# Forget-gate, stick-breaking and latent attention followed by a PEER expert layer

A Trainium2 kernel in Tile, and a series of changes to it. Each change is traced through the code, then its result is given.

The kernel takes 512 tokens of width 1024 through two attention parts and a PEER feed-forward part, with the residual kept in `xres` up to the PEER part. Weights stream through the two-slot tiles of `strm`. They are split into a high and a low F32R half, and `mm3` multiplies them as three matmuls into PSUM, whose banks carry the tags "mm", "s", "pt", "av" and "mi". ScalarE runs the activations, VectorE the element-wise work and scans, and GpSimd the masks, powers and some adds. `weave` interleaves the written order of an attention generator with that of a projection generator, so that the tensor engine has work while softmax steps run. Tile derives the semaphores and slot waits from the tile accesses, and the peer part is written under `tc.manual_schedule()`.

## The inputs

The reference program's inputs, by name, type and shape:

~~~text
x: float32 [1, 512, 1024]
meta_tokens: float32 [16, 1024]
norm_g: float32 [1, 1024]
w_in: float32 [1, 1024, 5128]
b_forget: float32 [1, 8]
pool_w: float32 [1, 4, 128, 128]
pool_scale: float32 [1, 512]
w_up_pool: float32 [1, 512, 1024]
w_up_attn: float32 [1, 512, 1024]
w_out: float32 [1, 1024, 1024]
final_norm_g: float32 [1024]
positions_2: int32 [1, 512]
attn_norm_2: float32 [1, 1024]
w_in_2: float32 [1, 1024, 2208]
cq_norm_2: float32 [1, 384]
w_uq_2: float32 [1, 384, 768]
ckv_norm_2: float32 [1, 256]
w_ukv_2: float32 [1, 256, 1024]
q_norm_2: float32 [1, 96]
k_norm_2: float32 [1, 96]
sb_out_norm_2: float32 [1, 512]
mla_out_norm_2: float32 [1, 512]
w_o_2: float32 [1, 1024, 1024]
ffn_norm_2: float32 [1, 1024]
peer_w_q_2: float32 [1, 1024, 2048]
peer_sub_keys_2: float32 [1, 2, 8, 128, 128]
peer_u_2: float32 [1, 16384, 1024]
peer_v_2: float32 [1, 16384, 1024]
~~~

## The kernel

This version passes the check below. Parts that the changes do not touch are left out, as marked.

~~~python
import math
from contextlib import ExitStack
import numpy as np
import concourse.bass as bass
import concourse.tile as tile
from concourse import mybir
from concourse._compat import with_exitstack
F32 = mybir.dt.float32
F32R = mybir.dt.float32r
BF16 = mybir.dt.bfloat16
I32 = mybir.dt.int32
F16 = mybir.dt.float16
U32 = mybir.dt.uint32
AF = mybir.ActivationFunctionType
OP = mybir.AluOpType
AX = mybir.AxisListType
PSUM = bass.MemoryType.PSUM
T = 512
TT = 4
D = 1024
KD = 8
NM = 16
H = 8
NX = 10
NAHEAD = 16 + NX
NEG = -1.0e30
EPS = 1e-6
INV_FREQ = [float(np.float32(1.0) / np.float32(10000.0 ** (j * 2.0 / 32.0))) for j in range(16)]
GN = {}
# ... lines 30 to 33 left out
NGAIN = _o
ROWS = {}
# ... lines 36 to 39 left out
def run_all(*gens):
    gens = [g for g in gens if g is not None]
    while gens:
        for g in list(gens):
            try:
                next(g)
            except StopIteration:
                gens.remove(g)
def drain(g):
    for _ in g:
        pass
@with_exitstack
def hybrid_mla_peer_kernel(ctx: ExitStack, tc: tile.TileContext, x, meta, gains, rows, bforget, wf, w1v, w1u, poolw,
                           wup, wout, pos, w2v, w2u, wcq, wckv, wuq, wukv, wo, wpq, skT, uT, peer_u, peer_v, out, stop=None):
    nc = tc.nc
    V, S, G, PE = nc.vector, nc.scalar, nc.gpsimd, nc.tensor
    glob = ctx.enter_context(tc.tile_pool(name="glob", bufs=1))
    scr = ctx.enter_context(tc.tile_pool(name="scr", bufs=1, space=bass.MemoryType.DRAM))
    px = ctx.enter_context(tc.tile_pool(name="px", bufs=1, side="right"))
    strm_stack = ctx.enter_context(ExitStack())
    strm = strm_stack.enter_context(tc.tile_pool(name="strm", bufs=2, side="right"))
    small = ctx.enter_context(tc.tile_pool(name="small", bufs=4))
    ps = ctx.enter_context(tc.tile_pool(name="ps", bufs=1, space=PSUM))
    man = ctx.enter_context(ExitStack())
    def bank(tag, bufs):
        return ps.tile([128, 512], F32, name=tag, tag=tag, bufs=bufs)
    def mm_bank():
        return bank("mm", 2)
    ident = glob.tile([128, 128], F32, name="ident")
    gain = glob.tile([128, NGAIN], F32, name="gain")
    mhalf = glob.tile([128, 8], F32, name="mhalf")
    bf_t = glob.tile([8, 1], F32, name="bf_t")
    xres = px.tile([128, TT, D], F32, name="xres", tag="xres")
    pA = ctx.enter_context(tc.tile_pool(name="pA", bufs=1))
    strmB = ctx.enter_context(ExitStack())
    pB = strmB.enter_context(tc.tile_pool(name="pB", bufs=1))
    def tA(shape, name, dt=F32, tag=None):
        return pA.tile(shape, dt, name=name, tag=tag)
    def tB(shape, name, dt=F32, tag=None):
        return pB.tile(shape, dt, name=name, tag=tag, bufs=2 if tag == "sc" else 1)
    G.memset(ident, 1.0)
    G.affine_select(ident, ident, pattern=[[1, 128]], compare_op=OP.is_equal, fill=0.0, base=0, channel_multiplier=-1)
    G.memset(mhalf, -0.5)
    identb, mask_c, mask_s, mask_k = [pB.tile([128, 128], BF16, name=n) for n in ("identb", "mask_c", "mask_s", "mask_k")]
    junkb = pB.tile([128, D], BF16, name="junkb")
# ... lines 85 to 92 left out
    def load_next():
        i = st["load"]
        if i < len(stream):
            n = stream[i].shape[1]
            r = strm.tile([128, 2048], F32, name="wraw", tag="wraw")
# ... lines 98 to 100 left out
    def split_next():
        i = st["split"]
        if i < len(stream):
            r, n = raws.pop(i)
            hi = strm.tile([128, 2048], F32R, name="whi", tag="whi")
            lo = strm.tile([128, 2048], F32R, name="wlo", tag="wlo")
# ... lines 107 to 110 left out
    def unit(k, n):
        i = st["use"]
        st["use"] += 1
        while st["split"] <= i:
            split_next()
            load_next()
# ... lines 117 to 119 left out
    def ahead():
        if st["split"] <= st["use"]:
            split_next()
            load_next()
    def mm3(o, L, R, start, stop):
        PE.matmul(o, L[0], R[0], start=start, stop=False)
        PE.matmul(o, L[0], R[1], start=False, stop=False)
        PE.matmul(o, L[1], R[0], start=False, stop=stop)
    def split_evac(hi, lo, src):
        S.activation(hi, src, AF.Copy)
        V.tensor_tensor(lo, src, hi.bitcast(F32), op=OP.subtract)
    def row_of(dst, name, eng=None):
        o, w = ROWS[name]
        (eng or nc.scalar).dma_start(dst, rows[:, o:o + w].to_broadcast([dst.shape[0], w]))
    def rstd_from_ss(ss, n, p=128, cols=1):
        t = small.tile([128, 8], F32, name="rs_t", tag="rs_t")
        r = small.tile([128, 8], F32, name="rs_r", tag="rs_r")
        V.tensor_scalar(t[:p, :cols], ss, 1.0 / n, EPS, op0=OP.mult, op1=OP.add)
        G.tensor_tensor(r[:p, :cols], t[:p, :cols], mhalf[:p, :cols], op=OP.pow)
        return r[:p, :cols]
    def col_of(pool, src, n, p=128):
        ss = small.tile([128, 1], F32, name="ss", tag="ss")
        S.activation(junkb[:p, :n], src, AF.Square, accum_out=ss[:p])
        return rstd_from_ss(ss[:p], n, p)
    def sel_of(pair, k, sl):
        return (pair[0][:, k, sl], pair[1][:, k, sl])
    def tok(tt):
        return slice(tt * 128, (tt + 1) * 128)
    def t_tile(u, m, rhs, nk, n=512, o=None):
        o = mm_bank() if o is None else o
        for k in range(nk):
            mm3(o[:, :n], sel_of(u, k, slice(m * 128, (m + 1) * 128)), rhs(k), k == 0, k == nk - 1)
        return o
    def mm_group(o, lhs, u, nk, k0=0, total=None):
        total = nk if total is None else total
        for k in range(nk):
            mm3(o, lhs(k0 + k), (u[0][:, k, :], u[1][:, k, :]), k0 + k == 0, k0 + k == total - 1)
    def tr_tile(src, cols, name="mm", bufs=2):
        b = bank(name, bufs)
        for i, c in enumerate(cols):
            PE.transpose(b[:, tok(i)], src[:, c * 128:(c + 1) * 128], ident)
        return b
    def tail(out_tile, a, b, c, tr, ev, after):
# ... lines 163 to 170 left out
        after(2); after(3)
    def weave(main, fill, rate):
        due = 0.0
        for _ in main:
            due += rate
            while due >= 1.0:
                next(fill, None)
                due -= 1.0
        for _ in fill:
            pass
    def tok_proj(lhs, add, last):
        for n in range(2):
            acc = [bank("s", 2), bank("pt", 2), bank("s", 2), bank("pt", 2)]
            for kc in range(2):
                u = unit(4, 512)
                def one(tt, u=u, kc=kc, acc=acc):
                    mm_group(acc[tt][:, :], lambda k: lhs(k, tok(tt)), u, 4, 4 * kc, 8)
                if n == 1 and kc == 1:
                    last(one, acc)
                    return
                for tt in range(TT):
# ... lines 192 to 194 left out
                    if kc == 1:
                        add(tt, acc[tt])
                if kc == 0 and n == 0:
                    yield
    with ExitStack() as c1:
        pH = c1.enter_context(tc.tile_pool(name="pH", bufs=1))
        p1 = c1.enter_context(tc.tile_pool(name="p1", bufs=1))
        def t1(shape, name, dt=F32, tag=None, bufs=None):
            return p1.tile(shape, dt, name=name, tag=tag or name, bufs=bufs)
# ... lines 204 to 224 left out
        hT = (pH.tile([128, 8, T], F32R, name="hT_hi", tag="hT_hi"), pH.tile([128, 8, T], F32R, name="hT_lo", tag="hT_lo"))
# ... lines 226 to 228 left out
        def late_consts():
            G.memset(identb, 1.0)
            G.affine_select(identb, identb, pattern=[[1, 128]], compare_op=OP.is_equal, fill=0.0, base=0, channel_multiplier=-1)
            G.memset(mask_c, 0.0)
            G.affine_select(mask_c, mask_c, pattern=[[-1, 128]], compare_op=OP.is_ge, fill=NEG, base=0, channel_multiplier=1)
            G.memset(mask_s, 0.0)
            G.affine_select(mask_s, mask_s, pattern=[[-1, 128]], compare_op=OP.is_gt, fill=NEG, base=0, channel_multiplier=1)
            G.memset(mask_k, 0.0)
            G.memset(mask_k[0:64, 64:128], NEG)
# ... lines 238 to 243 left out
        def n1_scale(tt):
            r = col_of(p1, xv[:, tt, :], D)
            V.scalar_tensor_tensor(xv[:, tt, :], xv[:, tt, :], r, g1row, op0=OP.mult, op1=OP.mult)
        def n1_t(tt):
            for kk in range(2):
                b = tr_tile(xv[:, tt, :], range(4 * kk, 4 * kk + 4))
                sl = (slice(None), slice(4 * kk, 4 * kk + 4), tok(tt))
                split_evac(hT[0][sl], hT[1][sl], b.rearrange("p (k t) -> p k t", k=4))
        def v_tile(tt, kc):
            if kc == 0:
                bk[tt] = bank("s" if tt % 2 else "pt", 2)
            mm_group(bk[tt][:, :], lambda k: sel_of(hT, k, tok(tt)), uv[kc], 4, 4 * kc, 8)
            if kc == 1:
                S.copy(vt[:, tt, :], bk[tt])
# ... lines 258 to 274 left out
        G.memset(bmask, 1.0)
        G.affine_select(bmask, bmask, pattern=[[-16, 4]], compare_op=OP.is_ge, fill=0.0, base=0, channel_multiplier=1)
        G.affine_select(bmask, bmask, pattern=[[16, 4]], compare_op=OP.is_ge, fill=0.0, base=15, channel_multiplier=-1)
        late_consts()
        v_tile(3, 0)
# ... lines 280 to 284 left out
        G.memset(sel, 1.0)
        G.affine_select(sel, sel, pattern=[[1, 8], [0, 128]], compare_op=OP.is_equal, fill=0.0, base=0, channel_multiplier=-1)
        S.activation(wf2[0], wf_t, AF.Copy)
        V.tensor_tensor(wf2[1], wf_t, wf2[0].bitcast(F32), op=OP.subtract)
# ... lines 289 to 304 left out
        def meta_v():
            o = mm_bank()
            PE.matmul(o[:64, :], eye2, vm, start=True, stop=True)
            V.tensor_tensor(vblk.rearrange("p u (h d) -> p u h d", h=4), o[:64, :].rearrange("p (u h d) -> p u h d", u=2, h=4),
                            bmask.unsqueeze(1).unsqueeze(3).to_broadcast([64, 2, 4, 64]), op=OP.mult)
# ... lines 310 to 316 left out
        def meta_b(key, dst):
            o2 = mm_bank()
            r2 = mres.pop(key)
            for m in range(2):
                PE.matmul(o2[:, m * 16:(m + 1) * 16], r2[:, m * 128:(m + 1) * 128], eye2[:, :16], start=True, stop=True)
            V.tensor_copy(dst, o2[:, :32].rearrange("p (m t) -> p m t", m=2))
        acc = [bank("s", 2), bank("pt", 2), bank("s", 2), bank("pt", 2)]
        for kc in range(2):
            u = unit(4, 512)
            for tt in range(TT):
                mm_group(acc[tt][:, :], lambda k: sel_of(hT, k, tok(tt)), u, 4, 4 * kc, 8)
                if tt == 0:
                    ahead()
                    if kc == 0:
                        meta_v()
                if kc == 1:
                    th = t1([128, 512], "th", bufs=2)
                    last_tanh = S.activation(th, acc[tt], AF.Tanh, scale=0.5)
                    V.scalar_tensor_tensor(zz[:, tt, :], th, 1.0, acc[tt], op0=OP.add, op1=OP.mult)
        bq, bm = mm_bank(), mm_bank()
        for k in range(KD):
            mm3(bq[:8, :], sel_of(wf2, k, slice(0, 8)), hx(k), k == 0, k == KD - 1)
        for k in range(KD):
            PE.matmul(bm[:8, :32], wf2[0][:, k, :], hL[:, k, :], start=(k == 0), stop=False)
            PE.matmul(bm[:8, :16], wf2[1][:, k, :], hL[:, k, 0:16], start=False, stop=(k == KD - 1))
        fz = t1([8, 528], "fz", tag="ws", bufs=2)
        fa = t1([8, 528], "fa", tag="ws", bufs=2)
        C = t1([8, 528], "C")
        with tc.issue_after(last_tanh.ins):
            S.preload_act_table_set("natural_log_exp_and_others")
        V.tensor_scalar(fz[:, 0:16], bm[:8, :16], bf_t, None, op0=OP.add)
        V.tensor_tensor(fz[:, 0:16], fz[:, 0:16], bm[:8, 16:32], op=OP.add)
        V.tensor_scalar(fz[:, 16:528], bq[:8, :], bf_t, None, op0=OP.add)
        S.activation(fa, fz, AF.Abs)
        S.activation(fa, fa, AF.Exp, scale=-1.0)
        S.activation(fa, fa, AF.Ln, bias=1.0)
        V.tensor_scalar(fz, fz, -1.0, 0.0, op0=OP.mult, op1=OP.max)
        V.tensor_tensor_scan(C, fz, fa, 0.0, op0=OP.add, op1=OP.add)
        one8 = t1([8, 128], "one8")
        G.memset(one8, 1.0)
        Cd = t1([8, 8, 16], "Cd")
        V.tensor_tensor(Cd, C[:, 0:16].unsqueeze(1).to_broadcast([8, 8, 16]), sel[:, :, 0:16], op=OP.mult)
        qT = qk[:, :4 * T].rearrange("p (m t) -> p m t", m=4)
        kT = qk[:, 4 * T:].rearrange("p (m t) -> p m t", m=4)
        for uu in range(2):
            u = unit(8, 256)
            for m in range(2):
                o = t_tile(u, m, hx, 8)
                if m == 0:
                    ahead()
                S.activation(qT[:, 2 * uu + m, :], o, AF.Copy, scale=0.125)
        cb = tA([128, 8, 528], "cb", tag="cb")
        for h in range(H):
# ... lines 370 to 385 left out
        def half_tile(u, m, rhs, o, part, nk=8):
            for k in range(part * nk // 2, (part + 1) * nk // 2):
                mm3(o, sel_of(u, k, slice(m * 128, (m + 1) * 128)), rhs(k), k == 0, k == nk - 1)
        def fill1():
            for uu in range(2):
                u = unit(8, 256)
                meta_a("u", u)
                for m in range(2):
                    o = mm_bank()
                    half_tile(u, m, hx, o, 0)
                    yield
                    half_tile(u, m, hx, o, 1)
                    if m == 0:
                        ahead()
                        meta_b("u", ut[:, 2 * uu:2 * uu + 2, 0:16])
                    S.activation(ut[:, 2 * uu + m, 16:528], o, AF.Copy)
                    yield
            meta_scores()
            psc = t1([128, 4], "psc")
            V.tensor_scalar(psc, gain[:, GN["pscale"]:GN["pscale"] + 4], 0.5, None, op0=OP.mult)
            for g in range(4):
                w = 2
                cur = ut[:, g, :]
                ws = t1([128, 528], "ws", bufs=2)
                G.tensor_tensor(ws[:, 1:528], cur[:, 1:528], cur[:, 0:527], op=OP.add)
                lo = 1
                while w < 2 << g:
                    w2 = t1([128, 528], "ws", bufs=2)
                    G.tensor_tensor(w2[:, lo + w:528], ws[:, lo + w:528], ws[:, lo:528 - w], op=OP.add)
                    lo += w
                    w *= 2
                    ws = w2
                pl = t1([128, 512], "pl", bufs=1)
                V.scalar_tensor_tensor(pl, ws[:, 16:528], 1.0 / w, cur[:, 16:528], op0=OP.mult, op1=OP.subtract)
                if g % 2 == 0:
                    u = unit(8, 256)
                o = mm_bank()
                half_tile(u, g % 2, hx, o, 0)
                yield
                half_tile(u, g % 2, hx, o, 1)
                if g % 2 == 0:
                    ahead()
                zp = t1([128, 512], "th", bufs=2)
                S.activation(zp, o, AF.Tanh, scale=0.5)
                V.scalar_tensor_tensor(zp, zp, 1.0, o, op0=OP.add, op1=OP.mult)
                o3 = mm_bank()
                PE.matmul(o3, pw[:, g, :], pl, start=True, stop=True)
                V.scalar_tensor_tensor(ut[:, g, 16:528], o3, psc[:, g:g + 1], zp, op0=OP.mult, op1=OP.mult)
                yield
            for uu in range(4):
                u = unit(8, 256)
                for m in range(2):
                    o = mm_bank()
                    half_tile(u, m, hx, o, 0)
                    yield
                    half_tile(u, m, hx, o, 1)
                    if m == 0:
                        ahead()
                    S.activation(tg[:, 2 * uu + m, :], o, AF.Tanh, scale=0.5)
                    yield
        scs, sums = {}, {}
# ... lines 447 to 459 left out
        def att_a(qt, g):
            n = 128 * (qt + 1)
            sc = tB([128, 4, 528], "sc", tag="sc")
            sm = small.tile([128, 4], F32, name="sum1", tag="sum1")
            scs[qt, g], sums[qt, g] = sc, sm
            mn2 = small.tile([128, 4], F32, name="mn2", tag="mn2")
# ... lines 466 to 468 left out
            for hh in range(4):
# ... lines 470 to 475 left out
                V.tensor_tensor_reduce(sc[:, hh, n0:16 + n], s[:, :w], cb[:, h, n0:16 + n], -1.0,
                                       mnm[:, h:h + 1] if qt == 3 else big, op0=OP.add, op1=OP.min,
                                       accum_out=mn2[:, hh:hh + 1])
                S.activation(sc[:, hh, 0:16 + n], sc[:, hh, 0:16 + n], AF.Exp, scale=-1.0,
                             bias=mn2[:, hh:hh + 1], accum_out=sm[:, hh:hh + 1])
                yield
        def att_b(qt, g):
# ... lines 483 to 490 left out
            rs = small.tile([128, 4], F32, name="rs1", tag="rs1")
# ... lines 492 to 510 left out
            yield
        def attention1():
            steps = [(qt, g) for qt in range(4) for g in range(2)]
            prev = None
            for s in steps + [None]:
                ga = att_a(*s) if s else iter(())
                gb = att_b(*prev) if prev else iter(())
                done = 0
                while done < 2:
                    done = 0
                    for gg in (ga, gb):
                        try:
                            next(gg)
                            yield
                        except StopIteration:
                            done += 1
                prev = s
        weave(attention1(), fill1(), 0.38)
        ya = tA([128, 2, 4, T], "ya", F32R, tag="qk")
        ga_t = tA([128, 8, T], "ga_t", tag="cb")
        frow = tB([128, 4, 528], "frow", tag="sc").rearrange("p a b -> p (a b)")[:, :D]
        n2row = tB([128, 4, 528], "n2row", tag="sc").rearrange("p a b -> p (a b)")[:, :D]
        row_of(frow, "final")
        row_of(n2row, "norm2")
        for uu in range(4):
            u = unit(8, 256)
            for m in range(2):
                o = t_tile(u, m, hx, 8)
                if m == 0:
                    ahead()
                S.activation(ga_t[:, 2 * uu + m, :], o, AF.Tanh, scale=0.5)
            c = uu
            b = bank("s" if c % 2 else "pt", 2)
            for tt in range(TT):
                PE.transpose(b[:, tok(tt)], zz[:, tt, c * 128:(c + 1) * 128], ident)
# ... lines 546 to 549 left out
        mg = (pH.tile([128, 8, T], F32R, name="mg_hi", tag="hT_hi"), pH.tile([128, 8, T], F32R, name="mg_lo", tag="hT_lo"))
        ypx = lambda k: (yp[:, 0, k, :], yp[:, 1, k, :])
        yax = lambda k: (ya[:, 0, k, :], ya[:, 1, k, :])
        for uu in range(4):
# ... lines 554 to 556 left out
            for m in range(2):
# ... lines 558 to 560 left out
                if m == 0:
                    ahead()
                m1 = t1([128, 512], "th", bufs=2)
                m2 = t1([128, 512], "pts", bufs=2)
                V.scalar_tensor_tensor(m2, ga_t[:, d, :], 1.0, o2, op0=OP.add, op1=OP.mult)
                V.scalar_tensor_tensor(m1, tg[:, d, :], 1.0, o, op0=OP.add, op1=OP.mult)
                G.tensor_tensor(m1, m1, m2, op=OP.add)
                S.activation(mg[0][:, d, :], m1, AF.Copy, scale=0.5)
                V.scalar_tensor_tensor(mg[1][:, d, :], m1, 0.5, mg[0][:, d, :].bitcast(F32), op0=OP.mult, op1=OP.subtract)
        for tt in range(TT):
# ... lines 571 to 574 left out
        rr = glob.tile([128, TT, 2], F32, name="rr")
        ssq = {tt: small.tile([128, 2, 2], F32, name="ssq", tag="ssq") for tt in range(TT)}
        def add_half(tt, n, a):
            d = xres[:, tt, n * 512:(n + 1) * 512]
            V.tensor_tensor(d, d, a, op=OP.add)
            S.activation(junkb[:, :512], d, AF.Square, accum_out=ssq[tt][:, n, 0:1])
            V.tensor_tensor(d, d, frow[:, n * 512:(n + 1) * 512], op=OP.mult)
            S.activation(junkb[:, :512], d, AF.Square, accum_out=ssq[tt][:, n, 1:2])
        uv2 = []
        def last1(one, acc):
            bks = {}
            def b_(tt):
                s2 = small.tile([128, 2], F32, name="s2", tag="s2")
                p2_ = small.tile([128, 2], F32, name="pp", tag="pp")
# ... lines 589 to 593 left out
            def c_(tt):
                for n in range(2):
                    sl = slice(n * 512, (n + 1) * 512)
                    V.scalar_tensor_tensor(xs[:, tt, sl], xres[:, tt, sl], rr[:, tt, 1:2], n2row[:, sl],
                                           op0=OP.mult, op1=OP.mult)
            def tr_(tt):
                names = (("mm", 2), ("mm", 2)) if tt % 2 == 0 else (("av", 1), ("mi", 1))
                bks[tt] = [tr_tile(xs[:, tt, :], range(4 * kk, 4 * kk + 4), *names[kk]) for kk in range(2)]
            def ev_(tt):
                for kk in range(2):
                    sl = (slice(None), slice(4 * kk, 4 * kk + 4), tok(tt))
                    split_evac(h2[0][sl], h2[1][sl], bks[tt][kk].rearrange("p (k t) -> p k t", k=4))
            vacc = []
            def after(tt):
# ... lines 608 to 616 left out
                for t in range(TT):
# ... lines 618 to 620 left out
                    S.copy(sv[:, t, :], vacc[t])
            tail(one, lambda tt: add_half(tt, 1, acc[tt]), b_, c_, tr_, ev_, after)
        for _ in tok_proj(lambda k, sl: sel_of(mg, k, sl), lambda tt, a: add_half(tt, 0, a), last1):
            pass
        for tt in range(TT):
            S.activation(xres[:, tt, :], xres[:, tt, :], AF.Copy, scale=rr[:, tt, 0:1])
    if stop == 1:
        for tt in range(TT):
            nc.sync.dma_start(out[tok(tt), :], xres[:, tt, :])
        return
    with ExitStack() as c2:
        p2 = c2.enter_context(tc.tile_pool(name="p2", bufs=1))
        def t2(shape, name, dt=F32, tag=None, bufs=None):
            return p2.tile(shape, dt, name=name, tag=tag or name, bufs=bufs)
# ... lines 635 to 637 left out
        def sqk_half(dst, scl, us, m, part, live):
            if part == 0:
                live["o"] = mm_bank()
            o = live["o"]
            for k in range(4 * part, 4 * part + 4):
                mm3(o, sel_of(us, k, slice((m % 2) * 128, (m % 2 + 1) * 128)), hx(k), k == 0, k == KD - 1)
            if part == 1:
                S.activation(dst[:, m, :], o, AF.Copy, scale=scl)
        posi = t2([128, TT], "posi", I32)
        nc.scalar.dma_start(posi, pos)
# ... lines 648 to 661 left out
        V.tensor_tensor(ang, posf.unsqueeze(2).to_broadcast([128, TT, 16]),
                        invf.unsqueeze(1).to_broadcast([128, TT, 16]), op=OP.mult)
        cs = t2([128, 2, TT, 16], "cs")
        rn = t2([128, TT, 16], "rn")
        C1, C2 = 6.28125, 0.0019350051879882812
        C3 = 2.0 * math.pi - C1 - C2
        MAGIC = 12582912.0
        for w in range(2):
            d = cs[:, w]
            V.tensor_scalar(rn, ang, 1.0 / (2.0 * math.pi), 0.25 if w == 0 else 0.0, op0=OP.mult, op1=OP.add)
            V.tensor_scalar(rn, rn, MAGIC, MAGIC, op0=OP.add, op1=OP.subtract)
            V.scalar_tensor_tensor(d, rn, -C1, ang, op0=OP.mult, op1=OP.add)
            V.scalar_tensor_tensor(d, rn, -C2, d, op0=OP.mult, op1=OP.add)
            V.scalar_tensor_tensor(d, rn, -C3, d, op0=OP.mult, op1=OP.add)
            if w == 0:
                V.tensor_scalar(d, d, math.pi / 2.0, None, op0=OP.add)
            V.tensor_scalar(d, d, 3.1415925, -3.1415925, op0=OP.min, op1=OP.max)
            last_sin = S.activation(d, d, AF.Sin)
        V.tensor_scalar(mrow[:, 0:96], mrow[:, 0:96], 96.0 ** -0.5, None, op0=OP.mult)
        with tc.issue_after(last_sin.ins):
            S.preload_act_table_set("natural_log_exp_and_others")
        for part in range(2):
            sqk_half(sk, 1.0, usk, 0, part, live)
        ready = {0}
        def heads_qk():
            uq_, uk_ = usq, usk
            for m in range(1, 4):
                if m == 2:
                    uq_ = unit(8, 256)
                for part in range(2):
                    sqk_half(sq, 0.125, uq_, m, part, live)
                    if part == 1 and m == 1:
                        ahead()
                    yield
                if m == 2:
                    uk_ = unit(8, 256)
                for part in range(2):
                    sqk_half(sk, 1.0, uk_, m, part, live)
                    if part == 1:
                        ready.add(m)
                        if m == 1:
                            ahead()
                    yield
            ahead()
# ... lines 706 to 726 left out
        def prep():
# ... lines 728 to 777 left out
            def q_norm(tt):
                q = cn["qn", tt]
                ss8 = small.tile([128, 8], F32, name="ss8", tag="ss8")
# ... lines 781 to 803 left out
            def k_norm(tt):
                kn = cn["kn", tt]
                ss8 = small.tile([128, 8], F32, name="ss8", tag="ss8")
# ... lines 807 to 814 left out
            def heads_T(which, tt, hg):
                if which not in mqk:
                    mqk[which] = tA([96, 8, T], "m" + which, tag="qk" if which == "qn" else "vz")
                src, dst = cn[which, tt], mqk[which]
# ... lines 819 to 881 left out
        def z_bank(i):
            return bank("mi", 1) if i % 3 == 2 else bank("s", 2)
        def z_bank4(i):
            return (mm_bank if i % 2 else lambda: bank("s", 2))()
        def segs(step):
            c, r_ = 0, []
            for h, qt in step:
                n = 128 * (qt + 1)
                r_.append((h, qt, c, n))
                c += n
            return r_, c
        def a_T(i, f, step, pts):
            sg, w = segs(step)
            pt = bank("pt", 2)
            for c in range(0, w, 128):
                PE.transpose(pt[:, c:c + 128], f[:, c:c + 128], ident)
            pts[i] = t2([128, 512], "pts", bufs=2)
            (S.copy if i % 2 else V.tensor_copy)(pts[i][:, :w], pt[:, :w])
        def a_V(i, step, pts, src, av, col):
            for h, qt, c, n in segs(step)[0]:
                for j in range(qt + 1):
                    PE.matmul(av[:, col(h, qt):col(h, qt) + 64], pts[i][:, c + j * 128:c + (j + 1) * 128],
                              src[:, j, h * 64:(h + 1) * 64], start=(j == 0), stop=(j == qt))
            pts.pop(i)
        def sb_attention(fill):
            steps = []
            for m in range(4):
                a, b = 2 * m, 2 * m + 1
                steps += [((a, 0), (a, 2)), ((b, 0), (b, 2)), ((a, 1),), ((b, 1),), ((a, 3),), ((b, 3),)]
            n_ = len(steps)
            zs, es, ms, fs, pts, avs = {}, {}, {}, {}, {}, {}
            def scores(i):
                while i // 6 not in ready:
                    next(fill)
                z = zs[i] = z_bank(i)
                for h, qt, c, n in segs(steps[i])[0]:
                    pr = slice(64 * (h % 2), 64 * (h % 2) + 64)
                    PE.matmul(z[:, c:c + n], sq[pr, h // 2, tok(qt)], sk[pr, h // 2, 0:n], start=True, stop=False)
                    PE.matmul(z[:, c + n - 128:c + n], identb, mask_s, start=False, stop=True)
            scores(0)
            for i in range(n_ + 3):
                if i + 1 < n_:
                    scores(i + 1)
                if i < n_:
                    w = segs(steps[i])[1]
                    es[i] = t2([128, 512], "sbe", bufs=2)
                    ms[i] = t2([128, 512], "sbm", bufs=2)
                    S.activation(es[i][:, :w], zs[i][:, :w], AF.Abs)
                    V.tensor_scalar(ms[i][:, :w], zs[i][:, :w], 0.0, None, op0=OP.max)
                    S.activation(es[i][:, :w], es[i][:, :w], AF.Exp, scale=-1.0)
                yield
                if 0 <= i - 1 < n_:
                    p = i - 1
                    sg, w = segs(steps[p])
                    f = fs[p] = t2([128, 512], "sbf", bufs=3)
                    for h, qt, c, n in sg:
                        rv_ = slice(c + n - 1, c - 1 if c else None, -1)
                        V.tensor_tensor_scan(f[:, rv_], ms[p][:, rv_], es[p][:, rv_], 0.0, op0=OP.add, op1=OP.add)
                    V.tensor_tensor(f[:, :w], zs[p][:, :w], f[:, :w], op=OP.subtract)
                    zs.pop(p), es.pop(p), ms.pop(p)
                if i < n_:
                    w = segs(steps[i])[1]
                    S.activation(es[i][:, :w], es[i][:, :w], AF.Ln, bias=1.0)
                if 0 <= i - 2 < n_:
                    a_T(i - 2, fs.pop(i - 2), steps[i - 2], pts)
                yield
                if 0 <= i - 1 < n_:
                    w = segs(steps[i - 1])[1]
                    S.activation(fs[i - 1][:, :w], fs[i - 1][:, :w], AF.Exp)
                if 0 <= i - 3 < n_:
                    m = (i - 3) // 6
                    if m not in avs:
                        avs[m] = bank("av", 1)
                    a_V(i - 3, steps[i - 3], pts, sv, avs[m], lambda h, qt: qt * 128 + (h % 2) * 64)
                    if (i - 3) % 6 == 5:
                        V.tensor_copy(sso[:, :, m * 128:(m + 1) * 128], avs.pop(m).rearrange("p (t d) -> p t d", t=4))
                yield
        def fill2():
            yield from heads_qk()
            yield from prep()
        fill = fill2()
        weave(sb_attention(fill), fill, 0.8)
        mqT, mkT = mqk["qn"], mqk["kn"]
        rows2 = t2([128, 2, D], "rows2", tag="ck")
        mix, frow2 = rows2[:, 0, :], rows2[:, 1, :]
        row_of(mix, "mix")
        row_of(frow2, "ffn")
        mxs = (tB([128, 4, T], "mxs_hi", F32R, tag="sc"), tB([128, 4, T], "mxs_lo", F32R, tag="sc"))
        mxm = (tB([128, 4, T], "mxm_hi", F32R, tag="ut"), t2([128, 4, T], "mxm_lo", F32R, tag="cq"))
        todo = []
        keep = {}
        def o_norm(src, key, half, dst, tt):
            def n0():
                keep[key] = col_of(p2, src, T)
            def n1():
                V.scalar_tensor_tensor(src, src, keep.pop(key), mix[:, half * 512:(half + 1) * 512], op0=OP.mult, op1=OP.mult)
            def n2():
                b = tr_tile(src, range(4), "mi", 1)
                split_evac(dst[0][:, :, tok(tt)], dst[1][:, :, tok(tt)], b.rearrange("p (k t) -> p k t", k=4))
            return [n0, n1, n2]
        def ml_attention():
            steps = []
            for g in range(2):
                steps.append(tuple((h, 0) for h in range(4 * g, 4 * g + 4)))
            for g in range(4):
                steps.append(((2 * g, 1), (2 * g + 1, 1)))
            steps += [((h, qt),) for qt in (2, 3) for h in range(H)]
            n_ = len(steps)
            zs, fs, pts, avs, sm = {}, {}, {}, {}, {}
            def scores(i):
                z = zs[i] = z_bank4(i)
                for h, qt, c, n in segs(steps[i])[0]:
                    PE.matmul(z[:, c:c + n], mqT[:, h, tok(qt)], mkT[:, h, 0:n], start=True, stop=False)
                    PE.matmul(z[:, c + n - 128:c + n], identb, mask_k, start=False, stop=True)
            for i in range(3):
                scores(i)
            for i in range(n_ + 2):
                if i + 3 < n_:
                    scores(i + 3)
                if i < n_:
                    sg, w = segs(steps[i])
                    nh, qt = len(sg), sg[0][1]
                    if qt not in sm:
                        sm[qt] = small.tile([128, 8], F32, name="sm8", tag="sm8")
                    nm = small.tile([128, 4], F32, name="nm", tag="nm")
# ... lines 1007 to 1014 left out
                if 0 <= i - 1 < n_:
                    a_T(i - 1, fs.pop(i - 1), steps[i - 1], pts)
                yield
                if 0 <= i - 2 < n_:
                    qt = steps[i - 2][0][1]
                    if qt not in avs:
                        avs[qt] = bank("av", 1)
                    a_V(i - 2, steps[i - 2], pts, mv, avs[qt], lambda h, qt: h * 64)
                    if i - 2 == n_ - 1 or steps[i - 1][0][1] != qt:
                        av = avs.pop(qt)
                        rs = small.tile([128, 8], F32, name="rs8", tag="rs8")
# ... lines 1026 to 1034 left out
        for _ in ml_attention():
            cnt += 1
            if todo and cnt % 2 == 0:
                todo.pop(0)()
        while len(todo) > 1:
            todo.pop(0)()
        h3 = (tA([128, 8, T], "h3_hi", F32R, tag="qk"), tA([128, 8, T], "h3_lo", F32R, tag="vz"))
        xt3 = tA([128, TT, D], "xt", tag="cb")
        xt0 = xt3[:, 0, :]
        ssf = {tt: small.tile([128, 2], F32, name="ssf", tag="ssf") for tt in range(TT)}
        rsf = {}
        def add_half2(tt, n, a):
            d = xres[:, tt, n * 512:(n + 1) * 512]
            V.tensor_tensor(d, d, a, op=OP.add)
            S.activation(junkb[:, :512], d, AF.Square, accum_out=ssf[tt][:, n:n + 1])
        def last2(one, acc):
            bks = {}
            def b_(tt):
                s2 = small.tile([128, 1], F32, name="s2f", tag="s2f")
                V.tensor_tensor(s2, ssf[tt][:, 0:1], ssf[tt][:, 1:2], op=OP.add)
                rsf[tt] = rstd_from_ss(s2, D)
            def c_(tt):
                for n in range(2):
                    sl = slice(n * 512, (n + 1) * 512)
                    V.scalar_tensor_tensor(xt3[:, tt, sl], xres[:, tt, sl], rsf[tt], frow2[:, sl], op0=OP.mult, op1=OP.mult)
            def tr_(tt):
                names = (("mm", 2), ("mm", 2)) if tt % 2 == 0 else (("av", 1), ("mi", 1))
                bks[tt] = [tr_tile(xt3[:, tt, :], range(4 * kk, 4 * kk + 4), *names[kk]) for kk in range(2)]
            def ev_(tt):
                for kk in range(2):
                    sl = (slice(None), slice(4 * kk, 4 * kk + 4), tok(tt))
                    split_evac(h3[0][sl], h3[1][sl], bks[tt][kk].rearrange("p (k t) -> p k t", k=4))
            def after(tt):
# ... lines 1068 to 1070 left out
                for m in {1: (0,), 2: (1,), 3: (0, 1)}.get(tt, ()):
                    sl = slice(256, 512) if tt == 3 else slice(0, 256)
                    for k in range(KD):
                        mm3(qbanks[m][:, sl], sel_of(st["q0"], k, slice(m * 128, (m + 1) * 128)), sel_of(h3, k, sl),
                            k == 0, k == KD - 1)
            tail(one, lambda tt: add_half2(tt, 1, acc[tt]), b_, c_, tr_, ev_, after)
            lo_eng["e"] = G
            ahead()
        qbanks = []
        mxl = lambda k, sl: sel_of(mxs, k, sl) if k < 4 else sel_of(mxm, k - 4, sl)
        for _ in tok_proj(mxl, lambda tt, a: add_half2(tt, 0, a), last2):
            todo.pop(0)()
    strmB.close()
    if stop == 2:
        for tt in range(TT):
            nc.sync.dma_start(out[tok(tt), :], xres[:, tt, :])
        return
    man.enter_context(tc.manual_schedule())
    ND = T - 128
    QS = [c * 128 for c in range(TT)]
    pP = ctx.enter_context(tc.tile_pool(name="pP", bufs=1))
    def tP(shape, name, dt=F32, tag=None, bufs=None):
        return pP.tile(shape, dt, name=name, tag=tag or name, bufs=bufs)
    acc = tP([128, D], "acc")
    I2 = tP([128, ND, 2], "I2", F16)
    J2 = tP([128, ND, 2], "J2", F16)
    g2 = tP([128, 2, ND, 2], "g2", F16)
    gg0 = tP([128, 8, 16], "gg0")
    idx = tP([128, 128], "idx", I32)
    pre = tP([128, 128], "pre")
    coef = tP([128, 128], "coef")
    iota = tP([128, 128], "iota", F16)
    G.iota(iota, pattern=[[1, 128]], base=0, channel_multiplier=0, allow_small_or_imprecise_dtypes=True)
    x2d = scr.tile([3, 128, D], F32, name="x2d")
    raw2 = []
# ... lines 1106 to 1141 left out
    def prep_x(kind, j):
        prep_half(kind, j, 0)
        prep_half(kind, j, 1)
    def u_stage(j):
# ... lines 1146 to 1151 left out
        return o
    G.tensor_copy(acc, xres[:, 0, :])
    for tt in range(1, TT):
        nc.scalar.dma_start(x2d[tt - 1], xres[:, tt, :])
    hx = lambda k: (h3[0][:, k, :], h3[1][:, k, :])
    for _ in range(3):
        raw_load()
    cR = ctx.enter_context(ExitStack())
    pR = cR.enter_context(tc.tile_pool(name="pR", bufs=1))
    def tR(shape, name, dt=F32, tag=None, bufs=None):
        return pR.tile(shape, dt, name=name, tag=tag or name, bufs=bufs)
# ... lines 1163 to 1179 left out
    NS = 136
# ... lines 1181 to 1238 left out
    Gx = px.tile([128, NX, ND], F32, name="Gx", tag="xres")
    Gr = []
    def gpre(j):
        return Gr[0][:, j, :] if j < 16 else Gx[:, j % NX, :]
    def run_ahead(i):
        j = early[i]
        if i + 1 < NAHEAD:
            prep_x("u", early[i + 1])
        o = u_stage(j)
        S.activation(gpre(j), o[:, :ND], AF.Gelu)
    NR = 8
    for h in range(8):
# ... lines 1251 to 1268 left out
        if h == 7:
            strm_stack.close()
            pGa = ctx.enter_context(tc.tile_pool(name="pGa", bufs=1, side="right"))
            Gr.extend(pGa.tile([128, 16, ND], F32, name=f"G{i}", tag=f"G{i}") for i in range(2))
# ... lines 1273 to 1285 left out
    for tt in range(1, TT):
# ... lines 1287 to 1292 left out
        S.copy(J2[:, sl, :], bc(1))
        S.activation(g2[:, 0, sl, :], bc(2), AF.Copy, scale=16384.0)
        V.scalar_tensor_tensor(g2[:, 1, sl, :], bc(2), 16384.0, g2[:, 0, sl, :], op0=OP.mult, op1=OP.subtract)
    cR.close()
    pV = ctx.enter_context(tc.tile_pool(name="pV", bufs=1))
    def tV(shape, name, dt=F32, tag=None, bufs=None):
        return pV.tile(shape, dt, name=name, tag=tag or name, bufs=bufs)
    Gr.append(tV([128, 16, ND], "G2"))
    def gslot(j):
        n = (16 + j) % 48
        return Gr[n // 16][:, n % 16, :]
    NB = 16
# ... lines 1305 to 1324 left out
    def build_mm(job):
# ... lines 1326 to 1334 left out
        for q in range(2):
            n = (n0 + 16 * q) % 48
            S.activation(Gr[n // 16][:, :, t0:t0 + NB], ov[:, 16 * q:16 * q + 16, :], AF.Copy, scale=1.0 / 16384.0)
    items = [("u", s) for s in range(24)]
    for s in range(24, 128):
# ... lines 1340 to 1351 left out
    def gather_step():
# ... lines 1353 to 1355 left out
        kind, s = items[i]
        while gi["load"] <= i:
            gather_load()
        t = gt.pop(i)
# ... lines 1360 to 1366 left out
        else:
            V.scalar_tensor_tensor(acc, t, coef[:, s:s + 1], acc, op0=OP.mult, op1=OP.add)
        gi["use"] += 1
        gather_load()
# ... lines 1371 to 1378 left out
    def v_half(j, n, w):
        hv = vw.pop((j, n))
        for tt in range(3):
            mm3(ob[2 * tt + n], (w[0][:, tok(tt)], w[1][:, tok(tt)]), hv, j == 0, j == 127)
# ... lines 1383 to 1386 left out
    for j in range(9 + NR, NAHEAD):
        run_ahead(j)
        while nb < ND // NB and nb * (NAHEAD - 10 - NR) <= (j - 8 - NR) * (ND // NB):
            pend.append(build(0, nb))
            nb += 1
# ... lines 1392 to 1404 left out
    for s in range(128):
# ... lines 1406 to 1439 left out
        jobs = nxt
    assert not todo and not jobs
    while gi["use"] < len(items):
        gather_step()
    nc.sync.dma_start(out[0:128, :], acc)
    for tt in range(3):
        for n in range(2):
# ... lines 1447 to 1450 left out
def _units(w, n):
    k, c = w.shape
    return np.ascontiguousarray(w.reshape(k // 128, 128, c // n, n).transpose(2, 1, 0, 3).reshape(c // n, 128, -1))
def _chunks(w, n, kc):
    k, c = w.shape
    a = w.reshape(k // (128 * kc), kc, 128, c // n, n).transpose(3, 0, 2, 1, 4)
    return np.ascontiguousarray(a.reshape(-1, 128, kc * n))
def _cols(v):
    return np.asarray(v).reshape(-1, 128).T
# ... lines 1460 to 1496 left out
def kernel(**inputs):
# ... lines 1498 to 1501 left out
    for name, a in lay_out(inputs).items():
        a = np.ascontiguousarray(a)
        arrays[f"in_{name}"] = a
        args.append(nc.dram_tensor(f"in_{name}", a.shape, mybir.dt.from_np(a.dtype), kind="ExternalInput").ap())
    args.append(nc.dram_tensor("out_0", (T, D), F32, kind="ExternalOutput").ap())
    with tile.TileContext(nc) as tc:
        hybrid_mla_peer_kernel(tc, *args)
    r = _run(nc, [arrays], core_ids=[0])
    return r.results[0]["out_0"].reshape(1, T, D)
~~~

## The check

Each version is built for the chip and then run in the instruction-level simulator with its race detector on. The run must end, and the outputs must be finite and agree with the reference within bounds. A version can fail by a data race (a PSUM bank conflict among them), a semaphore race, a deadlock, NaN or inf, wrong values, a read of memory that it has not written, or a refusal by the build. The simulator fills memory that was never written with NaN and refuses most reads of bytes that still belong to an earlier tile. Tile gives a tile its slot at its first write; tiles of one tag take their slots in the order in which the code first writes them, while other ready work may be reordered; a deadlock over slots is found when the kernel is built.

## Change 1, to the kernel above

This one passes the check and is taken as given; a later change starts from it.

~~~diff
--- before.py
+++ after.py
@@ -60,7 +60,7 @@
     strm = strm_stack.enter_context(tc.tile_pool(name="strm", bufs=2, side="right"))
     small = ctx.enter_context(tc.tile_pool(name="small", bufs=4))
     ps = ctx.enter_context(tc.tile_pool(name="ps", bufs=1, space=PSUM))
-    man = ctx.enter_context(ExitStack())
+    ctx.enter_context(tc.manual_schedule())
     def bank(tag, bufs):
         return ps.tile([128, 512], F32, name=tag, tag=tag, bufs=bufs)
     def mm_bank():
@@ -331,7 +331,7 @@
                         meta_v()
                 if kc == 1:
                     th = t1([128, 512], "th", bufs=2)
-                    last_tanh = S.activation(th, acc[tt], AF.Tanh, scale=0.5)
+                    S.activation(th, acc[tt], AF.Tanh, scale=0.5)
                     V.scalar_tensor_tensor(zz[:, tt, :], th, 1.0, acc[tt], op0=OP.add, op1=OP.mult)
         bq, bm = mm_bank(), mm_bank()
         for k in range(KD):
@@ -342,8 +342,7 @@
         fz = t1([8, 528], "fz", tag="ws", bufs=2)
         fa = t1([8, 528], "fa", tag="ws", bufs=2)
         C = t1([8, 528], "C")
-        with tc.issue_after(last_tanh.ins):
-            S.preload_act_table_set("natural_log_exp_and_others")
+        S.preload_act_table_set("natural_log_exp_and_others")
         V.tensor_scalar(fz[:, 0:16], bm[:8, :16], bf_t, None, op0=OP.add)
         V.tensor_tensor(fz[:, 0:16], fz[:, 0:16], bm[:8, 16:32], op=OP.add)
         V.tensor_scalar(fz[:, 16:528], bq[:8, :], bf_t, None, op0=OP.add)
@@ -525,7 +524,7 @@
                         except StopIteration:
                             done += 1
                 prev = s
-        weave(attention1(), fill1(), 0.38)
+        weave(attention1(), fill1(), 0.45)
         ya = tA([128, 2, 4, T], "ya", F32R, tag="qk")
         ga_t = tA([128, 8, T], "ga_t", tag="cb")
         frow = tB([128, 4, 528], "frow", tag="sc").rearrange("p a b -> p (a b)")[:, :D]
@@ -676,10 +675,9 @@
             if w == 0:
                 V.tensor_scalar(d, d, math.pi / 2.0, None, op0=OP.add)
             V.tensor_scalar(d, d, 3.1415925, -3.1415925, op0=OP.min, op1=OP.max)
-            last_sin = S.activation(d, d, AF.Sin)
+            S.activation(d, d, AF.Sin)
         V.tensor_scalar(mrow[:, 0:96], mrow[:, 0:96], 96.0 ** -0.5, None, op0=OP.mult)
-        with tc.issue_after(last_sin.ins):
-            S.preload_act_table_set("natural_log_exp_and_others")
+        S.preload_act_table_set("natural_log_exp_and_others")
         for part in range(2):
             sqk_half(sk, 1.0, usk, 0, part, live)
         ready = {0}
@@ -960,7 +958,7 @@
             yield from heads_qk()
             yield from prep()
         fill = fill2()
-        weave(sb_attention(fill), fill, 0.8)
+        weave(sb_attention(fill), fill, 1.1)
         mqT, mkT = mqk["qn"], mqk["kn"]
         rows2 = t2([128, 2, D], "rows2", tag="ck")
         mix, frow2 = rows2[:, 0, :], rows2[:, 1, :]
@@ -1085,7 +1083,6 @@
         for tt in range(TT):
             nc.sync.dma_start(out[tok(tt), :], xres[:, tt, :])
         return
-    man.enter_context(tc.manual_schedule())
     ND = T - 128
     QS = [c * 128 for c in range(TT)]
     pP = ctx.enter_context(tc.tile_pool(name="pP", bufs=1))
~~~

## Change 2, to the kernel above

~~~diff
--- before.py
+++ after.py
@@ -676,10 +676,9 @@
             if w == 0:
                 V.tensor_scalar(d, d, math.pi / 2.0, None, op0=OP.add)
             V.tensor_scalar(d, d, 3.1415925, -3.1415925, op0=OP.min, op1=OP.max)
-            last_sin = S.activation(d, d, AF.Sin)
+            S.activation(d, d, AF.Sin)
         V.tensor_scalar(mrow[:, 0:96], mrow[:, 0:96], 96.0 ** -0.5, None, op0=OP.mult)
-        with tc.issue_after(last_sin.ins):
-            S.preload_act_table_set("natural_log_exp_and_others")
+        S.preload_act_table_set("natural_log_exp_and_others")
         for part in range(2):
             sqk_half(sk, 1.0, usk, 0, part, live)
         ready = {0}
~~~

The change issues the second `S.preload_act_table_set` without the `tc.issue_after(last_sin.ins)` block and no longer keeps `last_sin`. Two things are to be checked: whether both `AF.Sin` activations on `cs` run with a table set that holds Sin wherever the scheduler puts the preload, and whether the later `AF.Exp` and `AF.Ln` in `sb_attention` run with a set that holds them.

The loop over `w` writes `S.activation(d, d, AF.Sin)` twice, on `cs[:, 0]` and `cs[:, 1]`. The removed block held one instruction, so it gave one edge, between the second Sin and the preload. `S.preload_act_table_set("natural_log_exp_and_others")` names a set and no tile: it reads nothing, writes no tile and takes no slot. Without the edge it may land before, between or after the two Sin activations. The Trainium skill's page "ScalarE: Activation LUTs" states that a pass of the compiler back end puts a load before every activation that needs one. A Sin that follows the preload thus gets its own set again, at the price of a table switch, and `cs` receives the same values.

In `sb_attention` each `es[i]` is written by `AF.Abs` from `zs[i]` and then goes through `AF.Exp` and `AF.Ln` in place, so the accesses to that tile keep their order. `natural_log_exp_and_others` holds both exp and ln. Where a Sin load has replaced it, the same pass loads a fitting set before the next Exp. All tile dependencies are unchanged, and the preload's place affects only time.

Verdict: it passes the check.

Result: the version passed the check.

## Change 3, on top of change 1

~~~diff
--- before.py
+++ after.py
@@ -905,11 +905,11 @@
             steps = []
             for m in range(4):
                 a, b = 2 * m, 2 * m + 1
-                steps += [((a, 0), (a, 2)), ((b, 0), (b, 2)), ((a, 1),), ((b, 1),), ((a, 3),), ((b, 3),)]
+                steps += [((a, 0), (a, 2)), ((b, 0), (b, 2)), ((a, 1), (b, 1)), ((a, 3),), ((b, 3),)]
             n_ = len(steps)
             zs, es, ms, fs, pts, avs = {}, {}, {}, {}, {}, {}
             def scores(i):
-                while i // 6 not in ready:
+                while i // 5 not in ready:
                     next(fill)
                 z = zs[i] = z_bank(i)
                 for h, qt, c, n in segs(steps[i])[0]:
@@ -947,11 +947,11 @@
                     w = segs(steps[i - 1])[1]
                     S.activation(fs[i - 1][:, :w], fs[i - 1][:, :w], AF.Exp)
                 if 0 <= i - 3 < n_:
-                    m = (i - 3) // 6
+                    m = (i - 3) // 5
                     if m not in avs:
                         avs[m] = bank("av", 1)
                     a_V(i - 3, steps[i - 3], pts, sv, avs[m], lambda h, qt: qt * 128 + (h % 2) * 64)
-                    if (i - 3) % 6 == 5:
+                    if (i - 3) % 5 == 4:
                         V.tensor_copy(sso[:, :, m * 128:(m + 1) * 128], avs.pop(m).rearrange("p (t d) -> p t d", t=4))
                 yield
         def fill2():
~~~

The change merges the steps `((a, 1),)` and `((b, 1),)` of `sb_attention` into one two-head step and counts five steps per head pair instead of six. Two things are to be checked: whether the two heads' scores and scans stay separate within one `z` bank and one `f` tile, and whether `ready`, `avs` and the copy into `sso` all agree on five steps per pair.

In the step `((a, 1), (b, 1))`, `segs` gives n = 256 for each head: head a owns columns 0 to 255 and head b 256 to 511 of one 512-column bank. The slices `rv_` run from 255 to 0 and from 511 to 256, so the scans in `f` stay apart. The partitions differ, however: `pr` is 0 to 63 for the even head a and 64 to 127 for the odd head b. The two `sq`/`sk` matmuls therefore use different row tiles of the array, and both write `z` on all 128 partitions. The step `((a, 0), (a, 2))` holds one head and so one row tile.

The first merged step is i = 2, where `z_bank` returns the "mi" bank. Between the two score matmuls stands only the `identb` matmul on the same queue, and no operand or slot makes the tensor engine wait there. The Trainium skill's page on PSUM leaves it to software to synchronize row tiles that write one bank and quadrant. Nothing does so here.

The counts agree: 20 steps, `i // 5`, `(i - 3) // 5` and `(i - 3) % 5 == 4`. Head b's scores race with head a's.

Verdict: it fails with a data race.

Result: the version failed with a data race.

~~~text
PsumBankConflict: PSUM bank conflict (core 0): PE WRITE(mi_3230) and the earlier PE WRITE(mi_3230) both use PSUM bank 6, partitions 0-31, and nothing orders them: the earlier instruction is PE instruction #2047 and engine PE is only synchronized with PE instructions through #1998. PSUM collision: two Tensor Engine matmuls from different row tiles (stationary operands at SBUF partitions 0 and 64, tiling mode 64x128) write the same PSUM bank quadrant (partitions 0-127 and 0-127) without ordering. The PE array runs different row tiles of one tiling mode concurrently; on trn2 this is NRT error 1004 (PSUM_COLLISION) at 4 or more fp32 columns per matmul and silently wrong sums at 1-2 columns. Order the two with a semaphore wait, or put them on different banks. (neuron-cc's scheduler fences such pairs, in a pass concourse does not run; Tile serializes the accesses to each PSUM bank.)
[cut]
~~~

## Change 4, to the kernel above

~~~diff
--- before.py
+++ after.py
@@ -342,8 +342,7 @@
         fz = t1([8, 528], "fz", tag="ws", bufs=2)
         fa = t1([8, 528], "fa", tag="ws", bufs=2)
         C = t1([8, 528], "C")
-        with tc.issue_after(last_tanh.ins):
-            S.preload_act_table_set("natural_log_exp_and_others")
+        S.preload_act_table_set("natural_log_exp_and_others")
         V.tensor_scalar(fz[:, 0:16], bm[:8, :16], bf_t, None, op0=OP.add)
         V.tensor_tensor(fz[:, 0:16], fz[:, 0:16], bm[:8, 16:32], op=OP.add)
         V.tensor_scalar(fz[:, 16:528], bq[:8, :], bf_t, None, op0=OP.add)
~~~

The change issues the first `S.preload_act_table_set` without the `tc.issue_after(last_tanh.ins)` block. Two things are to be checked: whether the four `AF.Tanh` activations into `th` run with a table set that holds Tanh wherever the scheduler puts the preload, and whether the `AF.Exp` and `AF.Ln` activations on `fa` run with a set that holds them.

In the loop over `kc` and `tt`, the four `S.activation(th, acc[tt], AF.Tanh, scale=0.5)` are written at `kc == 1`. The removed block held only `S.preload_act_table_set("natural_log_exp_and_others")`, so one edge disappears, between the last Tanh and the preload. The preload names no tile and takes no slot, so the scheduler may place it ahead of a Tanh. By the Trainium skill's page "ScalarE: Activation LUTs", a back-end pass puts a table load before every activation that needs one, so such a Tanh still runs with a set that holds it. The printed code already leaves table loads to this pass: `attention1` with its `AF.Exp` is woven with `fill1`, whose `AF.Tanh` writes `zp` and `tg`, and no preload is printed in either.

On `fa` the order is `AF.Abs` from `fz`, then `AF.Exp` in place, then `AF.Ln` in place with `bias=1.0`. Each reads what the one before wrote, so Tile keeps the three in order. The preloaded set holds exp and ln together; if a Tanh has displaced it, the pass puts a load before whichever of the Exp and the Ln needs one. `fa` and the scan into `C` get the same values, and only table switches can be added.

Verdict: it passes the check.

Result: the version passed the check.

## Change 5, to the kernel above

~~~diff
--- before.py
+++ after.py
@@ -953,7 +953,7 @@
                     if m not in avs:
                         avs[m] = bank("av", 1)
                     a_V(i - 3, steps[i - 3], pts, sv, avs[m], lambda h, qt: qt * 128 + (h % 2) * 64)
-                    if (i - 3) % 6 == 5:
+                    if (i - 3) % 5 == 4:
                         V.tensor_copy(sso[:, :, m * 128:(m + 1) * 128], avs.pop(m).rearrange("p (t d) -> p t d", t=4))
                 yield
         def fill2():
~~~

The change makes `sb_attention` copy `avs[m]` into `sso` when `(i - 3) % 5 == 4` instead of `(i - 3) % 6 == 5`. Two things are to be checked: whether each copy into `sso` comes after all the steps of pair `m` have written `avs[m]`, and whether each bank of tag "av" has its last read written before the next one is first written.

`steps` holds six entries per pair and 24 in all, and `m = (i - 3) // 6` still counts six. With k = i - 3, the new test is first true at k = 4, in pair 0. By then steps 0 to 4 have written (a,0), (a,2), (b,0), (b,2), (a,1), (b,1) and (a,3). Step 5, `((b, 3),)`, is the one that writes column 3·128 + 64, that is, columns 448 to 511, and it has not been written. The `V.tensor_copy` into `sso` reads all 512 columns of `avs.pop(m)`. In this tile, columns 448 to 511 were never written. The bank of tag "av" has one slot, which earlier tiles used whole, such as those of `tr_` in `last1` at odd `tt`. The read therefore covers bytes that still belong to an earlier tile.

The slot order itself holds: at k = 5 pair 0 is no longer in `avs`, so a new "av" bank is taken after that copy, and k = 6 takes another. The bank of k = 5 is never read, so (b,3) never reaches `sso`; this second fault comes after the copy at k = 4. On a chip, stale values would enter `sso`.

Verdict: it reads memory that it has not written, or goes out of bounds.

Result: the version read memory that it had not written, or went out of bounds.

~~~text
RuntimeError: Attempt to read data for psum tensor av_3354 (id: 210) accessed memory that's potentially conflicting with
  - av_2949 (line 65, id: 193)
~~~
